# A change to a kernel

A Trainium2 kernel in Tile for eight cores. Each change is traced through the code before it is run; then its result is given, and at the end why.

## The inputs

From the reference program:

~~~python
D_MODEL = 2048
BATCH = 1
SEQ = 256
DEPTH = 1
ATTN_WIDTH = D_MODEL // 2
CONV_WIDTH = D_MODEL - ATTN_WIDTH
HEAD_DIM = 128
N_HEADS = ATTN_WIDTH // HEAD_DIM
IN_COLS = 3 * ATTN_WIDTH + 2 * CONV_WIDTH
BLOCK = 256
TOP_BLOCKS = 3
Q_CHUNK = 16
CONV_K = 31
N_BUCKETS = 32
MAX_DISTANCE = 128
N_GROUPS = 4
EXPERTS_PER_GROUP = 8
N_EXPERTS = N_GROUPS * EXPERTS_PER_GROUP
EXPERT_TOP_K = 2
D_EXPERT = 256
PLE_DIM = 256
ALPHA = (2 * DEPTH) ** 0.25
BETA = (8 * DEPTH) ** -0.25
LN_EPS = 1e-5
kernel_name = "hymba_moba_conformer_hmoe_deepnorm"
_drawn_inputs = setup_float32
def setup_float32(seed: int = 0) -> dict:
    key = jax.random.key(0)
    ks = jax.random.split(key, 24)
    f32 = jnp.float32
    nrm = lambda k, shape, s: jax.random.normal(k, shape, f32) * s
    return {
        "x": nrm(ks[0], (BATCH, SEQ, D_MODEL), 1.0),
        "p": nrm(ks[1], (DEPTH, BATCH, SEQ, PLE_DIM), 1.0),
        "w_in": nrm(ks[2], (DEPTH, D_MODEL, IN_COLS), D_MODEL ** -0.5),
        "conv_w": nrm(ks[3], (DEPTH, CONV_K, CONV_WIDTH), CONV_K ** -0.5),
        "conv_b": nrm(ks[4], (DEPTH, CONV_WIDTH), 0.02),
        "conv_ln_g": 1.0 + nrm(ks[5], (DEPTH, CONV_WIDTH), 0.02),
        "conv_ln_b": nrm(ks[6], (DEPTH, CONV_WIDTH), 0.02),
        "w_out": nrm(ks[7], (DEPTH, ATTN_WIDTH + CONV_WIDTH, D_MODEL), BETA * D_MODEL ** -0.5),
        "rel_bias": nrm(ks[8], (N_BUCKETS, N_HEADS), 0.5),
        "ln1_g": 1.0 + nrm(ks[9], (DEPTH, D_MODEL), 0.02),
        "ln1_b": nrm(ks[10], (DEPTH, D_MODEL), 0.02),
        "router_g_w": nrm(ks[11], (DEPTH, D_MODEL, N_GROUPS), D_MODEL ** -0.5),
        "router_g_b": nrm(ks[12], (DEPTH, N_GROUPS), 0.01),
        "router_e_w": nrm(ks[13], (DEPTH, D_MODEL, N_EXPERTS), D_MODEL ** -0.5),
        "router_e_b": nrm(ks[14], (DEPTH, N_EXPERTS), 0.01),
        "expert_w_gu": nrm(ks[15], (DEPTH, N_EXPERTS, D_MODEL, 2 * D_EXPERT), D_MODEL ** -0.5),
        "expert_w_down": nrm(ks[16], (DEPTH, N_EXPERTS, D_EXPERT, D_MODEL), BETA * D_EXPERT ** -0.5),
        "ln2_g": 1.0 + nrm(ks[17], (DEPTH, D_MODEL), 0.02),
        "ln2_b": nrm(ks[18], (DEPTH, D_MODEL), 0.02),
        "ple_w": nrm(ks[19], (DEPTH, PLE_DIM, D_MODEL), 0.5 * PLE_DIM ** -0.5),
        "ple_gate_w": nrm(ks[20], (DEPTH, D_MODEL, D_MODEL), D_MODEL ** -0.5),
    }
def setup_float32(seed=0):
    import zlib
    import numpy as np
    out = dict(_drawn_inputs(seed))
    spreads = {}
    factors = {'conv_b': 3.532,
     'conv_ln_g': 6.003,
     'conv_ln_b': 5.896,
     'router_g_b': 6.491,
     'router_e_b': 5.383,
     'ln2_g': 2.909,
     'ln2_b': 2.928}
    for name, (base, spread) in spreads.items():
        noise = np.random.default_rng([zlib.crc32(name.encode()), seed]).standard_normal(out[name].shape)
        drawn = base * np.exp(spread * noise) if base else spread * noise
        out[name] = __import__('jax').numpy.asarray(drawn.astype(out[name].dtype))
    for name, factor in factors.items():
        out[name] = (out[name] * factor).astype(out[name].dtype)
    return out
def setup_inputs():
    return {k: jnp.asarray(v).astype(jnp.bfloat16) for k, v in setup_float32(0).items()}
~~~

## The kernel

This version passes the check below.

~~~python
import math
import numpy as np
from concourse import mybir
import concourse.bass as bass
from concourse.libnrt import logical_to_physical_core_id, CoreAddress
from concourse.replica_groups import get_dma_mask_from_physical
BF = mybir.dt.bfloat16
F32 = mybir.dt.float32
I32 = mybir.dt.int32
ALU = mybir.AluOpType
ACT = mybir.ActivationFunctionType
AX = mybir.AxisListType.X
MESH = ("core_a", "core_b", "hbm")
GROUPS = [list(range(8))]
ALPHA = 2.0 ** 0.25
EPS = 1e-5
NEG = -1e30
CAP = 64
def input_shard_spec():
    return {
        "conv_w": (None, None, MESH),
        "conv_b": (None, MESH),
        "conv_ln_g": (None, MESH),
        "conv_ln_b": (None, MESH),
        "rel_bias": (None, MESH),
        "expert_w_gu": (None, MESH, None, None),
        "expert_w_down": (None, MESH, None, None),
        "ple_w": (None, None, MESH),
        "ple_gate_w": (None, None, MESH),
    }
def _route(arm, rank):
    base = arm.logical - arm.logical % 8
    me = logical_to_physical_core_id(base + arm.logical % 8, arm.node_id_4)
    to = logical_to_physical_core_id(base + rank, arm.node_id_4)
    peer = CoreAddress.from_physical(to)
    return dict(pid=peer.pnc, routing_id=peer.rid, dma_engine_mask=get_dma_mask_from_physical(me, to))
def _engines_in(arm, rank):
    base = arm.logical - arm.logical % 8
    to = logical_to_physical_core_id(base + rank, arm.node_id_4)
    return sum(get_dma_mask_from_physical(logical_to_physical_core_id(base + r, arm.node_id_4), to).bit_count() for r in range(8) if r != rank)
def _bucket_onehot():
    n_b, max_d = 32, 128
    x = np.arange(384)
    r = 255 - x
    n = np.maximum(r, 0)
    half = n_b // 2
    nf = np.maximum(n, half).astype(np.float32)
    large = half + (np.log(nf / np.float32(half)) / np.float32(math.log(max_d / half)) * np.float32(n_b - half)).astype(np.int32)
    large = np.minimum(large, n_b - 1)
    b = np.where(n < half, n, large)
    oh = np.zeros((33, 384), np.float32)
    for i in range(384):
        if r[i] >= 0:
            oh[b[i], i] = 1.0
        else:
            oh[32, i] = 1.0
    return oh
def kernel(tc, ins, outs):
    nc = tc.nc
    V, S, T, G = nc.vector, nc.scalar, nc.tensor, nc.gpsimd
    onehot_dram = nc.inline_tensor(_bucket_onehot(), name="bucket_onehot")
    sync_dep = mybir.DependencyInfo(mybir.DependencyClass.Sync, mybir.DependencyReason.DATA)
    def send(cc, k, out, in_, **pattern):
        inc = cc.remote_dma_broadcast_einops(out, in_, remote_sem=cc.sems[k], **pattern)
        cc.wait_inc(cc.sems[k], inc, acquire=[out])
    with (
        tc.sbuf_pool(name="w", bufs=1) as wp,
        tc.sbuf_pool(name="c", bufs=1) as cp,
        tc.sbuf_pool(name="a", bufs=1) as ap,
        tc.sbuf_pool(name="t", bufs=4) as tp_,
        tc.sbuf_pool(name="b", bufs=6) as bp,
        tc.psum_pool(name="ps_mm", bufs=4) as pmm,
        tc.psum_pool(name="ps_sm", bufs=1) as psm,
        tc.psum_pool(name="ps_wm", bufs=1) as pwm,
        tc.psum_pool(name="ps_tp", bufs=2) as ptp,
    ):
        pid = nc.sync.partition_id()
        half_v = nc.vector.partition_id() & 1
        half_s = nc.scalar.partition_id() & 1
        mean_last = []
        def last_trigger():
            return [i for i in nc.cur_bb.bb.instructions if isinstance(i, mybir.InstRemoteDMABroadcastHostgenTriggerAnt)][-1]
        def rstd_of(sums, nm, m=1.0, r=None, behind=None):
            mean = ap.tile([128, 2], F32, name=nm + "_m")
            V.tensor_scalar(mean[:], sums[:, 0:2], 1.0 / m, None, op0=ALU.mult)
            v = ap.tile([128, 2], F32, name=nm + "_v")
            V.tensor_scalar(v[:], sums[:, 2:4], 1.0 / m, EPS, op0=ALU.mult, op1=ALU.add)
            for i in range(2):
                V.scalar_tensor_tensor(v[:, i:i + 1], mean[:, i:i + 1], mean[:, i:i + 1], v[:, i:i + 1], op0=ALU.mult, op1=ALU.subtract)
            last = V.tensor_scalar(v[:], v[:], -1.0, EPS, op0=ALU.mult, op1=ALU.max)
            r = ap.tile([128, 2], F32, name=nm + "_r") if r is None else r
            if behind is None:
                G.tensor_tensor(r[:, 0:2], v[:], nhalf[:], op=ALU.pow)
            else:
                with tc.issue_after(behind):
                    G.tensor_tensor(r[:, 0:2], v[:], nhalf[:], op=ALU.pow)
            mean_last.append(last)
            return mean, r
        wsrc = cp.tile([128, 128], BF, name="wsrc")
        V.memset(wsrc[:], 0.0)
        wps_ = pwm.tile([128, 512], F32, name="wm")
        def keep_clock(n, after=None, w=512):
            if after is None:
                for _ in range(n):
                    T.matmul(wps_[:, 0:w], wsrc[:], wsrc[:].unsqueeze(1).broadcast_to([128, w // 128, 128]), start=True, stop=True)
            else:
                with tc.issue_after(after.ins):
                    for _ in range(n):
                        T.matmul(wps_[:, 0:w], wsrc[:], wsrc[:].unsqueeze(1).broadcast_to([128, w // 128, 128]), start=True, stop=True)
        keep_clock(9)
        warm_act = cp.tile([1, 1], F32, name="warm_act")
        V.memset(warm_act[:], 0.0)
        S.activation(warm_act[:], warm_act[:], ACT.Tanh)
        diag = bp.tile([128, 31, 128], BF, name="diag", tag="big")
        xx = bp.tile([128, 2, 2048], BF, name="xx", tag="big")
        x = xx[:, 0, :].rearrange("p (i f) -> p i f", i=2)
        xT = xx[:, 1, :].rearrange("p (k t) -> p k t", k=8)
        paced = []
        def stream(out, in_, depth=4):
            d = nc.sync.dma_start(out=out, in_=in_)
            if len(paced) >= depth:
                tc.add_manual_dep(d.ins, paced[-depth].ins.name, sync_dep, reason="pace the weight stream")
            paced.append(d)
            return d
        def after(d, op):
            tc.add_manual_dep(d.ins, op.ins.name, sync_dep, reason="the exchange goes first")
        later = []
        cwt = cp.tile([31, 128], BF, name="cwt")
        S.dma_start(out=cwt[:], in_=ins["conv_w"][0])
        gu0 = wp.tile([128, 16, 512], BF, name="wgu0", tag="wgu0")
        S.dma_start(out=gu0[:, 0:2, :], in_=ins["expert_w_gu"][0, 0].rearrange("(k p) c -> p k c", p=128)[:, 0:2, :])
        relb = cp.tile([33, 1], BF, name="relb")
        V.memset(relb[:], NEG)
        S.dma_start(out=relb[0:32, :], in_=ins["rel_bias"][:, :])
        oh_f = tp_.tile([33, 384], F32, name="oh_f", tag="t2k")
        S.dma_start(out=oh_f[:], in_=onehot_dram[:])
        cbr = cp.tile([1, 128], BF, name="cbr")
        S.dma_start(out=cbr[:], in_=ins["conv_b"][:, :])
        for i in range(2):
            nc.sync.dma_start(out=x[:, i, :], in_=ins["x"][0, i * 128:(i + 1) * 128, bass.ds((pid & 1) * 1024, 1024)])
        wi = wp.tile([128, 5, 8, 256], BF, name="wi", tag="wdn")
        for j in (4, 3, 0, 1, 2):
            src = ins["w_in"][0, bass.ds((pid & 1) * 1024, 1024), bass.ds((pid & 6) * 128 + j * 1024, 256)].rearrange("(k p) c -> p k c", p=128)
            for kh in range(2):
                stream(wi[:, j, kh * 4:kh * 4 + 4], src[:, kh * 4:kh * 4 + 4])
        wo = wp.tile([128, 2, 2048], BF, name="wo", tag="wo")
        for r in (0, 1):
            for hh in range(2):
                d = stream(wo[:, r, hh * 1024:(hh + 1) * 1024], ins["w_out"][0, bass.ds(pid * 128 + r * 1024, 128), hh * 1024:(hh + 1) * 1024])
                if r == 0 and hh == 0:
                    wo_first = d
        cgb = cp.tile([1, 2, 128], BF, name="cgb")
        later.append(nc.sync.dma_start(out=cgb[:, 0, :], in_=ins["conv_ln_g"][:, :]))
        later.append(nc.sync.dma_start(out=cgb[:, 1, :], in_=ins["conv_ln_b"][:, :]))
        xown = ap.tile([128, 2, 256], BF, name="xown", tag="xown")
        for i in range(2):
            later.append(nc.sync.dma_start(
                out=xown[:, i, :],
                in_=ins["x"][0, bass.ds(pid * 16 + i * 128, 16), :].rearrange("a (q n) -> q a n", q=8),
            ))
        gu0_src = ins["expert_w_gu"][0, 0].rearrange("(k p) c -> p k c", p=128)
        def gu0_piece(k):
            stream(gu0[:, k * 2:(k + 1) * 2, :], gu0_src[:, k * 2:(k + 1) * 2, :])
        lnr = cp.tile([8, 4, 256], BF, name="lnr")
        for n, nm in enumerate(("ln1_g", "ln1_b")):
            later.append(nc.sync.dma_start(out=lnr[:, n, :], in_=ins[nm][0].rearrange("(q n) -> q n", q=8)))
        gu0_piece(1)
        wrg = cp.tile([128, 8, 8], BF, name="wrg")
        later.append(nc.sync.dma_start(out=wrg[:], in_=ins["router_g_w"][0].rearrange("(q f h) e -> f q (h e)", q=8, h=2)))
        wre = cp.tile([128, 8, 64], BF, name="wre")
        later.append(nc.sync.dma_start(out=wre[:], in_=ins["router_e_w"][0].rearrange("(q f h) e -> f q (h e)", q=8, h=2)))
        gu0_piece(2)
        pt_in = ap.tile([128, 2, 256], BF, name="pt_in")
        later.append(nc.sync.dma_start(out=pt_in[:], in_=ins["p"][0, 0].rearrange("(i p) f -> p i f", p=128)))
        rb = cp.tile([32, 36], BF, name="rb")
        gst = ap.tile([32, 128], BF, name="gst")
        small = [
            (rb[:, 0:4], ins["router_g_b"][0].partition_broadcast(32)),
            (rb[:, 4:36], ins["router_e_b"][0].partition_broadcast(32)),
            (lnr[:, 2, :], ins["ln2_g"][0].rearrange("(q n) -> q n", q=8)),
            (lnr[:, 3, :], ins["ln2_b"][0].rearrange("(q n) -> q n", q=8)),
            (gst[0:16, :], ins["ln2_g"][0].rearrange("(k p) -> k p", p=128)),
            (gst[16:32, :], ins["ln2_b"][0].rearrange("(k p) -> k p", p=128)),
        ]
        def load_small():
            if small:
                dst, src = small.pop(0)
                later.append(nc.sync.dma_start(out=dst, in_=src))
        gu0_piece(3)
        load_small()
        load_small()
        for k in range(4, 8):
            gu0_piece(k)
            if k > 4:
                load_small()
        wgu = [gu0]
        def load_gu(j):
            g = wp.tile([128, 16, 512], BF, name=f"wgu{j}", tag=f"wgu{j}")
            src = ins["expert_w_gu"][0, j].rearrange("(k p) c -> p k c", p=128)
            for k in range(8):
                if j == 2 and k == 4:
                    for kk in range(2):
                        stream(g[:, k * 2 + kk, :], src[:, k * 2 + kk, :])
                    continue
                if j == 1 and k == 5:
                    load_wple()
                stream(g[:, k * 2:(k + 1) * 2, :], src[:, k * 2:(k + 1) * 2, :])
                load_small()
            wgu.append(g)
        wple = wp.tile([128, 2, 256], BF, name="wple")
        mid = []
        def load_wple():
            mid.append(nc.sync.dma_start(out=wple[:], in_=ins["ple_w"][0].rearrange("(k p) c -> p k c", p=128)))
        for j in range(1, 3):
            load_gu(j)
        idb = cp.tile([128, 128], BF, name="idb")
        G.memset(idb[:], 1.0)
        G.affine_select(out=idb[:], in_=idb[:], pattern=[[-1, 128]], compare_op=ALU.is_equal, fill=0.0, base=0, channel_multiplier=1)
        flip = cp.tile([128, 128], BF, name="flip")
        G.memset(flip[:], 1.0)
        G.affine_select(out=flip[:], in_=flip[:], pattern=[[1, 128]], compare_op=ALU.is_equal, fill=0.0, base=-127, channel_multiplier=1)
        upper = cp.tile([128, 128], BF, name="upper")
        G.memset(upper[:], 1.0)
        G.affine_select(out=upper[:], in_=upper[:], pattern=[[1, 128]], compare_op=ALU.is_gt, fill=0.0, base=0, channel_multiplier=-1)
        ones_b = cp.tile([128, 128], BF, name="ones_b")
        G.memset(ones_b[:], 1.0)
        sel = cp.tile([128, 2, 32], BF, name="sel")
        G.memset(sel[:], 0.0)
        ft = cp.tile([16, 8, 16], BF, name="ft")
        G.memset(ft[:], 1.0)
        G.affine_select(out=ft[:], in_=ft[:], pattern=[[0, 8], [1, 16]], compare_op=ALU.is_equal, fill=0.0, base=0, channel_multiplier=-1)
        e8 = cp.tile([8, 8, 16], BF, name="e8")
        G.memset(e8[:], 1.0)
        G.affine_select(out=e8[:], in_=e8[:], pattern=[[1, 8], [0, 16]], compare_op=ALU.is_equal, fill=0.0, base=0, channel_multiplier=-1)
        nhalf = cp.tile([128, 2], F32, name="nhalf")
        G.memset(nhalf[:], -0.5)
        idf = cp.tile([128, 128], F32, name="idf")
        G.tensor_copy(idf[:], idb[:])
        iota_i = cp.tile([128, CAP], I32, name="iota_i")
        G.iota(iota_i[:], pattern=[[1, CAP]], base=1, channel_multiplier=0)
        iota_f = cp.tile([128, CAP], F32, name="iota_f")
        G.tensor_copy(iota_f[:], iota_i[:])
        oh_b = cp.tile([33, 384], BF, name="oh_b")
        G.tensor_copy(oh_b[:], oh_f[:])
        tps = [ptp.tile([128, 4, 256], BF, name="tp") for c in range(2)]
        for i in range(2):
            for k in range(8):
                x_tp = T.transpose(tps[k // 4][:, k % 4, i * 128:(i + 1) * 128], x[:, i, k * 128:(k + 1) * 128], idb[:])
            if i == 0:
                keep_clock(2, x_tp)
        for c in range(2):
            (V.tensor_copy if c == 0 else S.copy)(xT[:, c * 4:(c + 1) * 4, :], tps[c][:])
        cps = ptp.tile([128, 128], BF, name="tp")
        T.transpose(cps[:, 0:31], cwt[:], idb[0:31, 0:31])
        cparh = cp.tile([128, 31], F32, name="cparh")
        V.tensor_scalar(cparh[:], cps[:, 0:31], 0.5, None, op0=ALU.mult)
        bps_ = psm.tile([128, 512], F32, name="sm")
        T.matmul(bps_[:, 0:128], ft[:].rearrange("p q a -> p (q a)"), ft[:].rearrange("p q a -> p (q a)"), start=True, stop=True)
        blk = cp.tile([128, 128], F32, name="blk")
        V.tensor_scalar(blk[:], bps_[:, 0:128], 1.0 / 2048.0, None, op0=ALU.mult)
        for par in range(2):
            V.tensor_copy(sel[:, par, par * 16:par * 16 + 16], bps_[:, 0:16])
        bps = psm.tile([128, 512], F32, name="sm")
        T.matmul(bps[0:1, 0:384], relb[:], oh_b[:], start=True, stop=True)
        rv = cp.tile([1, 384], BF, name="rv")
        S.copy(rv[:], bps[0:1, 0:384])
        hank = cp.tile([128, 256], BF, name="hank")
        rva = rv[:]
        G.dma_start(out=hank[:], in_=bass.AP(tensor=rva.tensor, offset=rva.offset, ap=[list(rva.ap[0]), [1, 128], [1, 256]]))
        st_r = ap.tile([128, 8, 4], F32, name="st_r")
        cw = ap.tile([128, 2, 4], F32, name="cw")
        most8 = ap.tile([1, 8], F32, name="most8")
        pr_s = bp.tile([128, 5, 256], F32, name="pr_s", tag="big")
        pr_r = bp.tile([128, 5, 256], F32, name="pr_r", tag="big")
        mixr = bp.tile([128, 2, 8, 256], BF, name="mixr", tag="big")
        H = bp.tile([128, 8, 2, 256], BF, name="H", tag="big")
        with tc.collective(replica_groups=GROUPS, shared_outs=[pr_r[:], st_r[:], mixr[:], H[:], cw[:], most8[:]], sems=9) as ca:
            def project(j):
                ps = psm.tile([128, 512], F32, name="sm") if j == 2 else pmm.tile([128, 512], F32, name="mm")
                for b in range(2):
                    for k in range(8):
                        if j == 2:
                            T.matmul(ps[:, b * 256:(b + 1) * 256], xT[:, k, b * 128:(b + 1) * 128], wi[:, j, k, :], start=k == 0, stop=k == 7)
                        else:
                            T.matmul(ps[:, b * 256:(b + 1) * 256], wi[:, j, k, b * 128:(b + 1) * 128], xT[:, k, :], start=k == 0, stop=k == 7)
                return ps
            def block(ps, j, side):
                if j == 2:
                    return ps[:].rearrange("p (i c) -> p i c", i=2)[:, :, bass.ds(side * 128, 128)]
                return ps[:, bass.ds(side * 256, 256)]
            def view(t, j):
                return t[:, j, :].rearrange("p (i c) -> p i c", i=2) if j == 2 else t[:, j, :]
            def exchange(k, lo, hi):
                for arm in tc.SwitchCoreId([mybir.EngineType.Pool], n=128):
                    route = _route(arm, (arm.logical % 8) ^ 1)
                    assert route["dma_engine_mask"].bit_count() == 16
                    ca.remote_dma(pr_r[:, lo:hi], pr_s[:, lo:hi], remote_sem=ca.sems[k], **route)
                ca.wait_inc(ca.sems[k], 16, acquire=[pr_r[:, lo:hi]])
            scale_q = 128.0 ** -0.5
            gps = project(4)
            S.copy(view(pr_s, 4), block(gps, 4, 1 - half_s))
            aps = project(3)
            handed = S.copy(view(pr_s, 3), block(aps, 3, 1 - half_s))
            for d in [wo_first] + later:
                after(d, handed)
            for k in range(31):
                V.tensor_scalar(diag[:, k, :], idb[:], cparh[:, k:k + 1], None, op0=ALU.mult)
            exchange(5, 3, 5)
            qps = project(0)
            S.activation(view(pr_s, 0), block(qps, 0, 1 - half_s), ACT.Copy, scale=scale_q)
            kps = project(1)
            S.copy(view(pr_s, 1), block(kps, 1, 1 - half_s))
            exchange(6, 0, 2)
            th = tp_.tile([128, 256], F32, name="th", tag="t1k")
            V.tensor_tensor(th[:], block(gps, 4, half_v), view(pr_r, 4), op=ALU.add)
            S.activation(th[:], th[:], ACT.Tanh, scale=0.5)
            at_ = tp_.tile([128, 256], F32, name="at_", tag="t1k")
            V.tensor_tensor(at_[:], block(aps, 3, half_v), view(pr_r, 3), op=ALU.add)
            upad = ap.tile([128, 288], BF, name="upad")
            V.memset(upad[:, 0:30], 0.0)
            V.scalar_tensor_tensor(upad[:, 30:286], th[:], 1.0, at_[:], op0=ALU.add, op1=ALU.mult)
            yps = pmm.tile([128, 512], F32, name="mm")
            for i in range(2):
                for k in range(31):
                    T.matmul(yps[:, i * 128:(i + 1) * 128], upad[:, k + i * 128:k + i * 128 + 128], diag[:, k, :], start=k == 0, stop=False)
                last_mm = T.matmul(yps[:, i * 128:(i + 1) * 128], ones_b[0:1, :], cbr[:], start=False, stop=True)
            st_s = ap.tile([128, 4], F32, name="st_s")
            ysq = tp_.tile([128, 256], F32, name="ysq", tag="t1k")
            for i in range(2):
                V.tensor_reduce(st_s[:, i:i + 1], yps[:, i * 128:(i + 1) * 128], axis=AX, op=ALU.add)
                sq_op = S.activation(ysq[:, i * 128:(i + 1) * 128], yps[:, i * 128:(i + 1) * 128], ACT.Square, accum_out=st_s[:, 2 + i:3 + i])
            send(ca, 0, st_r[:], st_s[:], repeat="R p f -> S p R f")
            qT = ap.tile([128, 256], BF, name="qT")
            V.scalar_tensor_tensor(qT[:], block(qps, 0, half_v), scale_q, view(pr_r, 0), op0=ALU.mult, op1=ALU.add)
            kT = ap.tile([128, 256], BF, name="kT")
            k_op = V.tensor_tensor(kT[:], block(kps, 1, half_v), view(pr_r, 1), op=ALU.add)
            cgh = cp.tile([128, 2, 128], F32, name="cgh")
            cgp = ptp.tile([128, 512], F32, name="tp")
            with tc.issue_after(last_mm.ins):
                T.matmul(cgp[:, 0:256], ones_b[0:1, :], cgb[:].rearrange("p a c -> p (a c)"), start=True, stop=True)
            with tc.issue_after(sq_op.ins):
                S.activation(cgh[:].rearrange("p a c -> p (a c)"), cgp[:, 0:256], ACT.Copy, scale=0.5)
            probs = ap.tile([128, 2, 256], BF, name="probs", tag="probs")
            for i in range(2):
                w = 128 * (i + 1)
                sp = pmm.tile([128, 512], F32, name="mm")
                T.matmul(sp[:, 0:w], qT[:, i * 128:(i + 1) * 128], kT[:, 0:w], start=True, stop=False)
                qk_mm = T.matmul(sp[:, 0:w], flip[:], hank[:, 128 * (1 - i):128 * (1 - i) + w], start=False, stop=True)
                with tc.issue_after(sq_op.ins):
                    mx = ap.tile([128, 1], F32, name=f"mx{i}")
                    V.tensor_reduce(mx[:], sp[:, 0:w], axis=AX, op=ALU.max, negate=True)
                    pe = tp_.tile([128, 256], F32, name=f"pe{i}", tag="t1k")
                    sm = ap.tile([128, 1], F32, name=f"smx{i}")
                    S.activation(pe[:, 0:w], sp[:, 0:w], ACT.Exp, bias=mx[:], accum_out=sm[:])
                    rs = ap.tile([128, 1], F32, name=f"rs{i}")
                    V.reciprocal(rs[:], sm[:])
                    V.tensor_scalar(probs[:, i, 0:w], pe[:, 0:w], rs[:], None, op0=ALU.mult)
            with tc.issue_after(qk_mm.ins):
                vps = project(2)
            v_op = S.copy(view(pr_s, 2), block(vps, 2, 1 - half_s))
            after(paced[17], sq_op)
            for d in paced[18:22]:
                after(d, v_op)
            exchange(8, 2, 3)
            cst = ap.tile([128, 4], F32, name="cst")
            V.tensor_reduce(cst[:], st_r[:].rearrange("p r f -> p f r"), axis=AX, op=ALU.add)
            cmu, crs = rstd_of(cst, "cv", 1024.0)
            ptt = ptp.tile([128, 3, 128], BF, name="tp")
            for n, (i, jt) in enumerate(((0, 0), (1, 0), (1, 1))):
                ptt_tp = T.transpose(ptt[:, n, :], probs[:, i, jt * 128:(jt + 1) * 128], idb[:])
            keep_clock(16, ptt_tp, 256)
            yc = tp_.tile([128, 256], F32, name="yc", tag="t1k")
            yt = tp_.tile([128, 256], F32, name="yt", tag="t1k")
            ysl = ap.tile([128, 2, 128], BF, name="ysl")
            for i in range(2):
                V.scalar_tensor_tensor(yc[:, i * 128:(i + 1) * 128], yps[:, i * 128:(i + 1) * 128], cmu[:, i:i + 1], cgh[:, 0, :], op0=ALU.subtract, op1=ALU.mult)
            for i in range(2):
                yc_op = V.scalar_tensor_tensor(yc[:, i * 128:(i + 1) * 128], yc[:, i * 128:(i + 1) * 128], crs[:, i:i + 1], cgh[:, 1, :], op0=ALU.mult, op1=ALU.add)
            S.activation(yt[:], yc[:], ACT.Tanh)
            vt = ap.tile([128, 2, 128], BF, name="vt")
            with tc.issue_after(yc_op.ins):
              V.tensor_tensor(vt[:], block(vps, 2, half_v), view(pr_r, 2), op=ALU.add)
            pTt = ap.tile([128, 3, 128], BF, name="pTt")
            with tc.issue_after(yc_op.ins):
                V.tensor_copy(pTt[:], ptt[:])
            ops_ = pmm.tile([128, 512], F32, name="mm")
            T.matmul(ops_[:, 0:128], vt[:, 0, :], pTt[:, 0, :], start=True, stop=True)
            T.matmul(ops_[:, 128:256], vt[:, 0, :], pTt[:, 1, :], start=True, stop=False)
            pv_mm = T.matmul(ops_[:, 128:256], vt[:, 1, :], pTt[:, 2, :], start=False, stop=True)
            catT = ap.tile([128, 2, 256], BF, name="catT", tag="catT")
            cat_op = S.copy(catT[:, 0, :], ops_[:, 0:256])
            V.scalar_tensor_tensor(ysl[:].rearrange("p i c -> p (i c)"), yt[:], 1.0, yc[:], op0=ALU.add, op1=ALU.mult)
            ytp = ptp.tile([128, 256], BF, name="tp")
            for i in range(2):
                T.transpose(ytp[:, i * 128:(i + 1) * 128], ysl[:, i, :], idb[:])
            V.tensor_copy(catT[:, 1, :], ytp[:])
            mixs = bp.tile([128, 8, 2, 256], BF, name="mixs", tag="big")
            of = bp.tile([128, 2, 8, 256], BF, name="of", tag="big")
            n_ev = 0
            for i in range(2):
                for nb in range(4):
                    ps = pmm.tile([128, 512], F32, name="mm")
                    for r in range(2):
                        mix_mm = T.matmul(ps[:], catT[:, r, i * 128:(i + 1) * 128], wo[:, r, nb * 512:(nb + 1) * 512], start=r == 0, stop=r == 1)
                    mix_cp = (V.tensor_copy if n_ev % 2 == 0 else S.copy)(mixs[:, nb * 2:nb * 2 + 2, i, :], ps[:].rearrange("p (q n) -> p q n", q=2))
                    if n_ev == 3:
                        after(mid[0], mix_cp)
                    if n_ev == 6:
                        with tc.issue_after(mix_cp.ins):
                            V.memset(of[:], 0.0)
                    if n_ev == 7:
                        for d in paced[26:30]:
                            after(d, mix_cp)
                    n_ev += 1
                send(ca, 1 if i == 0 else 7, mixr[:, i], mixs[:, :, i, :], rearrange="R (S a) q f -> S (R a) q f", sizes={"a": 16, "q": 8})
            lnt = cp.tile([128, 4, 256], BF, name="lnt")
            for n in range(2):
                lnps = ptp.tile([128, 512], F32, name="tp")
                with tc.issue_after(mix_mm.ins):
                    T.matmul(lnps[:], e8[:].rearrange("p q a -> p (q a)"), lnr[:, n * 2:n * 2 + 2, :].rearrange("p g n -> p (g n)"), start=True, stop=True)
                with tc.issue_after(mix_cp.ins):
                    S.copy(lnt[:, n * 2:n * 2 + 2, :].rearrange("p g n -> p (g n)"), lnps[:])
            lnp = {nm: lnt[:, n, :] for n, nm in enumerate(("ln1_g", "ln1_b", "ln2_g", "ln2_b"))}
            keep_clock(15, pv_mm, 256)
            load_gu(3)
            wdn = wp.tile([128, 8, 2048], BF, name="wdn", tag="wdn")
            srd = ins["expert_w_down"][0].rearrange("j (k p) c -> p (j k) c", p=128)
            for nb in range(4):
                for jp in range(4):
                    stream(wdn[:, jp * 2:jp * 2 + 2, nb * 512:(nb + 1) * 512], srd[:, jp * 2:jp * 2 + 2, nb * 512:(nb + 1) * 512], 4 if nb < 3 else 7)
            wg = wp.tile([128, 16, 256], BF, name="wg", tag="wo")
            srg = ins["ple_gate_w"][0].rearrange("(k p) c -> p k c", p=128)
            for k in range(4):
                stream(wg[:, k * 4:(k + 1) * 4, :], srg[:, k * 4:(k + 1) * 4, :])
            def stats_of(pss, mm, resid, nm):
                st = ap.tile([128, 4], F32, name=nm + "st")
                z = tp_.tile([128, 2, 256], F32, name=nm + "z", tag="t2k")
                sq = tp_.tile([128, 2, 256], F32, name=nm + "sq", tag="t2k")
                for i in range(2):
                    V.scalar_tensor_tensor(z[:, i, :], resid[:, i, :], ALPHA, pss[i][:, 0:256], op0=ALU.mult, op1=ALU.add, accum_out=st[:, i:i + 1])
                    S.activation(sq[:, i, :], z[:, i, :], ACT.Square, accum_out=st[:, 2 + i:3 + i])
                sps = psm.tile([128, 512], F32, name="sm")
                smm = T.matmul(sps[:, 0:4], blk[:], st[:], start=True, stop=True)
                if nm == "l1":
                    keep_clock(10, mm, 128)
                    keep_clock(10, smm, 128)
                return z, sps
            h = ap.tile([128, 2, 256], F32, name="h")
            hb = ap.tile([128, 2, 256], BF, name="hb")
            pss = []
            for i in range(2):
                ps = pmm.tile([128, 512], F32, name="mm")
                for par in range(2):
                    for g in range(4):
                        l1_mm = T.matmul(ps[g * 32:(g + 1) * 32, 0:256], sel[:, par, :], mixr[:, i, 2 * g + par, :], start=par == 0, stop=par == 1, tile_position=(0, g * 32))
                pss.append(ps)
            z1, ms1 = stats_of(pss, l1_mm, xown, "l1")
            pT = ap.tile([128, 2, 256], BF, name="pT")
            pps = ptp.tile([128, 2, 256], BF, name="tp")
            for i in range(2):
                for k in range(2):
                  with tc.issue_after(l1_mm.ins):
                    T.transpose(pps[:, k, i * 128:(i + 1) * 128], pt_in[:, i, k * 128:(k + 1) * 128], idb[:])
            S.copy(pT[:], pps[:])
            pwp = psm.tile([128, 512], F32, name="sm")
            for i in range(2):
                for k in range(2):
                  with tc.issue_after(l1_mm.ins):
                    T.matmul(pwp[:, i * 256:(i + 1) * 256], pT[:, k, i * 128:(i + 1) * 128], wple[:, k, :], start=k == 0, stop=k == 1)
            pw = ap.tile([128, 2, 256], F32, name="pw")
            S.activation(pw[:].rearrange("p i n -> p (i n)"), pwp[:], ACT.Copy, scale=0.5)
            zg = tp_.tile([128, 2, 256], F32, name="zg", tag="t2k")
            for i in range(2):
                zg_op = G.tensor_tensor(zg[:, i, :], z1[:, i, :], lnp["ln1_g"], op=ALU.mult)
            mu1, r1 = rstd_of(ms1, "l1")
            nmu = ap.tile([128, 2], F32, name="nmu")
            V.tensor_scalar(nmu[:], mu1[:], -1.0, None, op0=ALU.mult)
            for i in range(2):
              with tc.issue_after(mean_last[-1].ins):
                V.scalar_tensor_tensor(zg[:, i, :], lnp["ln1_g"], nmu[:, i:i + 1], zg[:, i, :], op0=ALU.mult, op1=ALU.add)
            hsum = ap.tile([128, 2], F32, name="hsum")
            for i in range(2):
                V.scalar_tensor_tensor(h[:, i, :], zg[:, i, :], r1[:, i:i + 1], lnp["ln1_b"], op0=ALU.mult, op1=ALU.add, accum_out=hsum[:, i:i + 1])
            for i in range(2):
                hb_op = S.copy(hb[:, i, :], h[:, i, :])
            for d in paced[34:36]:
                after(d, hb_op)
            send(ca, 2, H[:].rearrange("p q i n -> p q (i n)"), hb[:].rearrange("p i n -> p (i n)"), repeat="R (q a) f -> S (R a) q f", sizes={"a": 16, "q": 8})
            wrb = cp.tile([128, 16, 36], F32, name="wrb")
            with tc.issue_after(zg_op.ins):
                G.tensor_copy(wrb[:, :, 0:4], wrg[:].rearrange("p q (h e) -> p (q h) e", h=2))
                G.tensor_copy(wrb[:, :, 4:36], wre[:].rearrange("p q (h e) -> p (q h) e", h=2))
            hps = ptp.tile([128, 512], F32, name="tp")
            for i in range(2):
                for hf in range(2):
                    c = hf * 2 + i
                    T.transpose(hps[:, c * 128:(c + 1) * 128], h[:, i, hf::2], idf[:])
            hT = tp_.tile([128, 2, 8, 2, 16], F32, name="hT", tag="t2k")
            for hf in range(2):
                (V.tensor_copy if hf == 0 else S.copy)(hT[:, hf].rearrange("p q i a -> p i q a"), hps[:, hf * 256:(hf + 1) * 256].rearrange("p (i q a) -> p i q a", i=2, q=8))
            lps = psm.tile([128, 512], F32, name="sm")
            n_mm = 0
            for hf in range(2):
                for q in range(8):
                    r_mm = T.matmul(lps[0:32, 0:36], hT[:, hf, q].rearrange("p i a -> p (i a)"), wrb[:, q * 2 + hf, :], start=n_mm == 0, stop=n_mm == 15)
                    n_mm += 1
            keep_clock(16, l1_mm, 128)
            keep_clock(23, r_mm, 256)
            lg = ap.tile([32, 36], F32, name="lg")
            V.tensor_tensor(lg[:], lps[0:32, 0:36], rb[:], op=ALU.add)
            ngm = ap.tile([32, 1], F32, name="ngm")
            V.tensor_reduce(ngm[:], lg[:, 0:4], axis=AX, op=ALU.max, negate=True)
            eg = ap.tile([32, 4], F32, name="eg")
            sg = ap.tile([32, 1], F32, name="sg")
            S.activation(eg[:], lg[:, 0:4], ACT.Exp, bias=ngm[:], accum_out=sg[:])
            gneg = ap.tile([32, 4], F32, name="gneg")
            V.tensor_scalar(gneg[:], lg[:, 0:4], ngm[:], -NEG, op0=ALU.add, op1=ALU.mult)
            le = ap.tile([32, 4, 8], F32, name="le")
            V.tensor_tensor(le[:], lg[:, 4:36].rearrange("p (g e) -> p g e", g=4), gneg[:].unsqueeze(2).broadcast_to([32, 4, 8]), op=ALU.add)
            le2 = le[:].rearrange("p g e -> p (g e)")
            t8 = ap.tile([32, 8], F32, name="t8")
            V.max(t8[:], le2)
            ee = ap.tile([32, 1], F32, name="ee")
            S.activation(ee[:], t8[:, 0:1], ACT.Exp, scale=-1.0, bias=t8[:, 1:2])
            m1 = ap.tile([32, 32], F32, name="m1")
            V.tensor_scalar(m1[:], le2, t8[:, 0:1], None, op0=ALU.is_equal)
            m2 = ap.tile([32, 32], F32, name="m2")
            V.tensor_scalar(m2[:], le2, t8[:, 1:2], None, op0=ALU.is_equal)
            den = ap.tile([32, 1], F32, name="den")
            V.scalar_tensor_tensor(den[:], ee[:], 1.0, sg[:], op0=ALU.add, op1=ALU.mult)
            V.reciprocal(den[:], den[:])
            top = V.scalar_tensor_tensor(m1[:], m2[:], ee[:], m1[:], op0=ALU.mult, op1=ALU.add)
            for d in paced[36:40]:
                after(d, top)
            c1 = ap.tile([32, 32], F32, name="c1")
            V.tensor_scalar(c1[:], m1[:], den[:], None, op0=ALU.mult)
            send(ca, 3, cw[:], c1[:], rearrange="R (i a) (S j) -> S (R a) i j", sizes={"i": 2, "a": 16, "j": 4})
            msk = ap.tile([128, 2, 4], BF, name="msk")
            V.tensor_scalar(msk[:], cw[:], 0.0, None, op0=ALU.is_gt)
            cps2 = psm.tile([128, 512], F32, name="sm")
            T.matmul(cps2[:, 0:4], upper[:], msk[:, 0, :], start=True, stop=True)
            T.matmul(cps2[:, 4:8], upper[:], msk[:, 1, :], start=True, stop=False)
            T.matmul(cps2[:, 4:8], ones_b[:], msk[:, 0, :], start=False, stop=True)
            T.matmul(cps2[:, 8:12], ones_b[:], msk[:, 0, :], start=True, stop=False)
            cps_mm = T.matmul(cps2[:, 8:12], ones_b[:], msk[:, 1, :], start=False, stop=True)
            pos = ap.tile([128, 8], F32, name="pos")
            V.scalar_tensor_tensor(pos[:], cps2[:, 0:8], 1.0, msk[:].rearrange("p i j -> p (i j)"), op0=ALU.add, op1=ALU.mult)
            most = ap.tile([1, 1], F32, name="most")
            V.tensor_reduce(most[:], cps2[0:1, 8:12], axis=AX, op=ALU.max)
            keep_clock(4, cps_mm, 256)
            send(ca, 4, most8[:], most[:], repeat="R p f -> S p (R f)")
        P = ap.tile([128, 8, CAP], BF, name="P")
        xg = bp.tile([128, 16, 256], BF, name="xg", tag="big")
        yb = bp.tile([128, 2, 4, 512], BF, name="yb", tag="big")
        fs = bp.tile([128, 8, 2, 256], BF, name="fs", tag="big")
        PT = ap.tile([128, 4, 128], BF, name="PT")
        aths = [ap.tile([128, 2, CAP], F32, name=f"ath{j}") for j in range(4)]
        avs = [ap.tile([128, 2, CAP], F32, name=f"av{j}") for j in range(4)]
        acts = [ap.tile([128, 2, CAP], BF, name=f"at{j}") for j in range(4)]
        def Pi(t, i, st):
            return t[:, i * 4 + st * 2:i * 4 + st * 2 + 2, :].rearrange("p j s -> p (j s)")
        def Pall(t, i):
            return t[:, i * 4:(i + 1) * 4, :].rearrange("p j s -> p (j s)")
        gcol = cp.tile([128, 16], F32, name="gcol")
        gcb = cp.tile([128, 32], BF, name="gcb")
        def gate_up(PT, acts, fill):
            for i in range(2):
                V.tensor_tensor(P[:, i * 4:i * 4 + 4], pos[:, i * 4:i * 4 + 4].unsqueeze(2).broadcast_to([128, 4, CAP]), iota_f[:].unsqueeze(1).broadcast_to([128, 4, CAP]), op=ALU.is_equal)
            PW = ap.tile([128, 8, CAP], BF, name="PW", tag="PW")
            G.tensor_tensor(PW[:], P[:], cw[:].rearrange("p i j -> p (i j)").unsqueeze(2).broadcast_to([128, 8, CAP]), op=ALU.mult)
            for kb in range(8):
                ps = pmm.tile([128, 512], F32, name="mm")
                for kk in range(2):
                    k = kb * 2 + kk
                    for i in range(2):
                        T.matmul(ps[:, kk * 256:(kk + 1) * 256], H[:, k // 2, i, (k % 2) * 128:(k % 2 + 1) * 128], Pall(P, i), start=i == 0, stop=i == 1)
                (V.tensor_copy if kb % 2 == 0 else S.copy)(xg[:, kb * 2:(kb + 1) * 2, :].rearrange("p k s -> p (k s)"), ps[:])
            for j in range(4):
                gp = pmm.tile([128, 4, CAP], F32, name="mm")
                if j == 0:
                    T.matmul(gp[:].rearrange("p f s -> p (f s)"), wsrc[:], wsrc[:].unsqueeze(1).broadcast_to([128, 2, 128]), start=True, stop=False)
                    for k in range(16):
                        for ft_ in range(4):
                            T.matmul(gp[:, ft_, :], wgu[j][:, k, ft_ * 128:(ft_ + 1) * 128], xg[:, k, j * CAP:(j + 1) * CAP], start=False, stop=k == 15 and ft_ == 3)
                else:
                    for ft_ in range(4):
                        for k in range(16):
                            gu_mm = T.matmul(gp[:, ft_, :], wgu[j][:, k, ft_ * 128:(ft_ + 1) * 128], xg[:, k, j * CAP:(j + 1) * CAP], start=k == 0, stop=k == 15)
                S.activation(aths[j][:], gp[:, 0:2, :], ACT.Tanh, scale=0.5)
                V.scalar_tensor_tensor(avs[j][:], aths[j][:], 1.0, gp[:, 0:2, :], op0=ALU.add, op1=ALU.mult)
                V.tensor_tensor(acts[j][:], avs[j][:], gp[:, 2:4, :], op=ALU.mult)
                if j == 1:
                    tps = ptp.tile([128, 4, 128], BF, name="tp")
                    for st in range(2):
                        for i in range(2):
                            with tc.issue_after(gu_mm.ins):
                                T.transpose(tps[:, st * 2 + i, :], Pi(PW, i, st), idb[:])
                    V.tensor_copy(PT[:], tps[:])
                if j == 1 and fill:
                    gtp = ptp.tile([128, 32], BF, name="tp")
                    with tc.issue_after(gu_mm.ins):
                        T.transpose(gtp[:], gst[:], idb[0:32, 0:32])
                    V.tensor_copy(gcol[:], gtp[:, 0:16])
                    V.tensor_copy(gcb[:], gtp[:])
                    hsp = psm.tile([128, 512], F32, name="sm")
                    with tc.issue_after(gu_mm.ins):
                        T.matmul(hsp[:, 0:2], blk[:], hsum[:], start=True, stop=True)
                    V.tensor_copy(hsum[:], hsp[:, 0:2])
                    for i in range(2):
                        V.tensor_scalar(h[:, i, :], h[:, i, :], hsum[:, i:i + 1], None, op0=ALU.subtract)
        def down(nb, acts, y):
            for st in range(2):
                ps = pmm.tile([128, 512], F32, name="mm")
                for k in range(2):
                    for jj in range(2):
                        j = st * 2 + jj
                        T.matmul(ps[jj * CAP:(jj + 1) * CAP, :], acts[j][:, k, :], wdn[:, j * 2 + k, nb * 512:(nb + 1) * 512], start=k == 0, stop=k == 1, tile_position=(0, jj * CAP))
                if st == 0:
                    V.tensor_scalar(y(st, nb), ps[:], 0.5, None, op0=ALU.mult)
                else:
                    S.activation(y(st, nb), ps[:], ACT.Copy, scale=0.5)
        def combine(nb, PT, y, accumulate):
            for i in range(2):
                ps = pmm.tile([128, 512], F32, name="mm")
                for st in range(2):
                    mm = T.matmul(ps[:], PT[:, st * 2 + i, :], y(st, nb), start=st == 0, stop=st == 1)
                dst = fs[:, nb * 2:nb * 2 + 2, i, :]
                src = ps[:].rearrange("p (q n) -> p q n", q=2)
                if accumulate:
                    V.tensor_tensor(dst, src, dst, op=ALU.add)
                else:
                    (V.tensor_copy if i == 0 else S.copy)(dst, src)
            return mm
        def y_main(st, nb):
            return yb[:, st, nb, :]
        gate_up(PT, acts, True)
        fr = bp.tile([128, 4, 2, 512], BF, name="fr", tag="big")
        def to_owners(cb, k, dst, nb):
            inc = cb.remote_dma_broadcast_einops(dst[:, nb], fs[:, nb * 2:nb * 2 + 2].rearrange("p q i n -> p q (i n)"), remote_sem=cb.sems[k], rearrange="R (S a) q f -> S (R a) q f", sizes={"a": 16, "q": 2})
            return inc
        gwc = ap.tile([128, 256], F32, name="gwc")
        cbc = ap.tile([128, 256], F32, name="cbc")
        with tc.collective(replica_groups=GROUPS, shared_outs=[fr[:]], sems=4) as cb:
            incs = []
            down(0, acts, y_main)
            for nb in range(4):
                if nb < 3:
                    down(nb + 1, acts, y_main)
                f_mm = combine(nb, PT, y_main, False)
                incs.append(to_owners(cb, nb, fr, nb))
            after(paced[-1], f_mm)
            cbp = pmm.tile([128, 512], F32, name="mm")
            with tc.issue_after(f_mm.ins):
                for kk in range(12):
                    for hh in range(2):
                        T.matmul(cbp[hh * 64:(hh + 1) * 64, 0:256], gcb[:, hh * 16 + kk:hh * 16 + kk + 1].broadcast_to([128, 64]), wg[:, kk, :], start=kk == 0, stop=False, tile_position=(0, hh * 64))
            keep_clock(4, f_mm)
            for nb in range(4):
                cb.wait_inc(cb.sems[nb], incs[nb], acquire=[fr[:, nb]])
        gT = yb[:].rearrange("p s b f -> p (s b f)").rearrange("p (i r f) -> p i r f", i=2, r=8)
        h2c = ap.tile([128, 2, 256], BF, name="h2c")
        rst = ap.tile([128, 4], F32, name="rst")
        h2b = ap.tile([128, 2, 256], BF, name="h2b")
        h2T = ap.tile([128, 2, 16, 2, 8], BF, name="h2T", tag="catT")
        late = [mybir.EngineType.PE, mybir.EngineType.DVE, mybir.EngineType.Activation, mybir.EngineType.Pool, mybir.EngineType.SP]
        fr2 = of[:].rearrange("p i r n -> p (i r n)").rearrange("p (b q f) -> p b q f", b=4, q=2)
        def finish(cd, k, again):
            nm = "l3" if again else "l2"
            pss = [pmm.tile([128, 512], F32, name="mm") for i in range(2)]
            for nb in range(4):
                for i in range(2):
                    for q in range(2):
                        l2_mm = T.matmul(pss[i][nb * 32:(nb + 1) * 32, 0:256], sel[:, q, :], (fr2 if again else fr)[:, nb, q, i * 256:(i + 1) * 256], start=q == 0, stop=q == 1, tile_position=(0, nb * 32))
            if not again:
                with tc.issue_after(l2_mm.ins):
                    for kk in range(12, 16):
                        for hh in range(2):
                            T.matmul(cbp[hh * 64:(hh + 1) * 64, 0:256], gcb[:, hh * 16 + kk:hh * 16 + kk + 1].broadcast_to([128, 64]), wg[:, kk, :], start=False, stop=kk == 15, tile_position=(0, hh * 64))
            z2, ms2 = stats_of(pss, l2_mm, h, nm)
            for i in range(2):
                tp2 = ptp.tile([128, 2, 128], F32, name="tp")
                for hf in range(2):
                    l2_tp = T.transpose(tp2[:, hf, :], z2[:, i, hf * 128:(hf + 1) * 128], idf[:])
                h2T_op = V.tensor_tensor(h2T[:, i].rearrange("p a h q -> p h q a"), tp2[:].rearrange("p h (q a) -> p h q a", q=8), gcol[:].rearrange("p (q h) -> p h q", h=2).unsqueeze(3).broadcast_to([128, 2, 8, 16]), op=ALU.mult)
                send(cd, k + i, gT[:, i], h2T[:, i].rearrange("p a h q -> p (a h q)"), repeat="R p f -> S p R f")
            if not again:
                keep_clock(6, l2_tp, 256)
                for hh in range(2):
                    S.activation(gwc[hh * 64:(hh + 1) * 64, :], cbp[0:64, 0:256], ACT.Copy, scale=-1.0)
                    S.copy(cbc[hh * 64:(hh + 1) * 64, :], cbp[64:128, 0:256])
            rm = ap.tile([128, 4], F32, name="rm" + nm)
            trig = last_trigger()
            with tc.issue_after(h2T_op.ins):
                mu2, _ = rstd_of(ms2, nm, 1.0, rm, trig)
            V.tensor_tensor(rm[:, 2:4], mu2[:], rm[:, 0:2], op=ALU.mult)
            send(cd, k + 2, rst[:], rm[0:16, :], repeat="R a i -> S (R a) i")
            for i in range(2):
                with tc.issue_after(mean_last[-1].ins):
                    V.scalar_tensor_tensor(z2[:, i, :], z2[:, i, :], mu2[:, i:i + 1], lnp["ln2_g"], op0=ALU.subtract, op1=ALU.mult)
                V.scalar_tensor_tensor(h2b[:, i, :], z2[:, i, :], rm[:, i:i + 1], lnp["ln2_b"], op0=ALU.mult, op1=ALU.add)
            send(cd, k + 3, h2c[:].rearrange("p i n -> p (i n)"), h2b[:].rearrange("p i n -> p (i n)"), rearrange="R (S a) f -> S (R a) f", sizes={"a": 16})
            base = tp_.tile([128, 2, 256], F32, name="base", tag="t2k")
            for i in range(2):
                gv = gT[:, i].rearrange("p r (a h q) -> p (r a) h q", h=2, q=8)
                V.scalar_tensor_tensor(base[:, i, :], gwc[:], rst[:, 2 + i:3 + i], cbc[:], op0=ALU.mult, op1=ALU.add)
                parts = ((0, 256),) if i == 0 else ((0, 128), (128, 128))
                for lo, w in parts:
                    c = slice(lo, lo + w)
                    dst = hb[:, i, c] if again else of[:, i, 0, c]
                    ps = pmm.tile([128, 512], F32, name="mm")
                    for kk in range(16):
                        T.matmul(ps[:, 0:w], gv[:, :, kk % 2, kk // 2], wg[:, kk, c], start=kk == 0, stop=kk == 15)
                    tg = tp_.tile([128, 256], F32, name=f"tg{i}", tag="t1k")
                    first = V.scalar_tensor_tensor(tg[:, 0:w], ps[:, 0:w], rst[:, i:i + 1], base[:, i, c], op0=ALU.mult, op1=ALU.add)
                    if i == 1 and lo == 0 and not again:
                        tc.add_manual_dep(first.ins, prev_o.ins.name, mybir.DependencyInfo(mybir.DependencyClass.NoSync, mybir.DependencyReason.DATA), reason="finish the first half first")
                    S.activation(tg[:, 0:w], tg[:, 0:w], ACT.Tanh, scale=0.5)
                    V.scalar_tensor_tensor(tg[:, 0:w], tg[:, 0:w], 1.0, pw[:, i, c], op0=ALU.add, op1=ALU.mult)
                    prev_o = V.tensor_tensor(dst, tg[:, 0:w], h2c[:, i, c], op=ALU.add)
                if again:
                    dst = xg[:].rearrange("p k s -> p (k s)").rearrange("p (i r n) -> p i r n", i=2, r=8)[:, i]
                    send(cd, k + 4 + i, dst, hb[:, i, :], repeat="R p f -> S p R f")
                    nc.sync.dma_start(out=outs[0][0, i * 128:(i + 1) * 128, :], in_=dst.rearrange("p r n -> p (r n)"))
                    continue
                for arm in tc.SwitchCoreId([mybir.EngineType.Pool], n=128):
                    r = arm.logical % 8
                    if r == 0:
                        cd.wait_inc(cd.sems[k + 4 + i], _engines_in(arm, 0), acquire=[of[:, i]])
                    else:
                        cd.remote_dma(of[:, i, r, :], of[:, i, 0, :], remote_sem=cd.sems[k + 4 + i], **_route(arm, 0))
                with tc.If(pid == 0):
                    nc.sync.dma_start(out=outs[0][0, i * 128:(i + 1) * 128, :], in_=of[:, i].rearrange("p r n -> p (r n)"))
        all_most = ap.tile([1, 1], F32, name="all_most")
        V.tensor_reduce(all_most[:], most8[:], axis=AX, op=ALU.max)
        most_i = ap.tile([1, 1], I32, name="most_i")
        V.tensor_copy(most_i[:], all_most[:])
        with tc.collective(replica_groups=GROUPS, shared_outs=[gT[:], h2c[:], of[:], rst[:], xg[:]], sems=13) as cd:
            finish(cd, 0, False)
            most_v = nc.values_load(most_i[:], engines=late, min_val=0, max_val=256)
            with tc.If(most_v > CAP):
                V.memset(fs[:], 0.0)
                with tc.For_i(0, 256 // CAP):
                    gate_up(PT, acts, False)
                    for nb in range(4):
                        down(nb, acts, y_main)
                        combine(nb, PT, y_main, True)
                    V.tensor_scalar(pos[:], pos[:], -float(CAP), None, op0=ALU.add)
                total = 0
                for nb in range(4):
                    total += to_owners(cd, 12, fr2, nb)
                cd.wait_inc(cd.sems[12], total, acquire=[of[:]])
                finish(cd, 6, True)
~~~

## The check

Each version is built for the chip and then run in the instruction-level simulator with its race detector on. The run must end, and the outputs must be finite and agree with the reference within bounds. A version can fail by a data race, a semaphore race, a deadlock, NaN or inf, wrong values, a read of memory that it has not written, or a refusal by the build. The simulator fills memory that was never written with NaN and refuses most reads of bytes that still belong to an earlier tile. Tile gives a tile its slot at its first write; tiles of one tag take their slots in the order in which the code first writes them, while other ready work may be reordered; a deadlock over slots is found when the kernel is built.

## Change 1, to the kernel above

~~~diff
--- before.py
+++ after.py
@@ -544,9 +544,10 @@
             T.matmul(cps2[:, 8:12], ones_b[:], msk[:, 0, :], start=True, stop=False)
             cps_mm = T.matmul(cps2[:, 8:12], ones_b[:], msk[:, 1, :], start=False, stop=True)
             pos = ap.tile([128, 8], F32, name="pos")
-            V.scalar_tensor_tensor(pos[:], cps2[:, 0:8], 1.0, msk[:].rearrange("p i j -> p (i j)"), op0=ALU.add, op1=ALU.mult)
+            V.scalar_tensor_tensor(pos[:], cps2[:, 0:8], 41.0, msk[:].rearrange("p i j -> p (i j)"), op0=ALU.add, op1=ALU.mult)
             most = ap.tile([1, 1], F32, name="most")
             V.tensor_reduce(most[:], cps2[0:1, 8:12], axis=AX, op=ALU.max)
+            V.tensor_scalar(most[:], most[:], 40.0, None, op0=ALU.add)
             keep_clock(4, cps_mm, 256)
             send(ca, 4, most8[:], most[:], repeat="R p f -> S p (R f)")
         P = ap.tile([128, 8, CAP], BF, name="P")
~~~

### Trace

1. Hunk by hunk.
 - `pos` hunk: the immediate 1.0 becomes 41.0. It touches `pos` [128, 8] F32, `cps2` columns 0 to 7 in PSUM, and `msk`.
 - `most` hunk: a new in-place `V.tensor_scalar` adds 40.0 to `most` [1, 1], which `send(ca, 4, ...)` then broadcasts into `most8`. No new tile, tag or semaphore.

2. Are the operands legal? The `pos` instruction still reads one PSUM input and one SBUF input. The new add is SBUF to SBUF on VectorE with fp32 immediates. It reads `most` written one line earlier by `tensor_reduce`; the Trainium skill's VectorE page says a same-engine read-after-write is not safe by itself, and Tile inserts that wait from the tracked dependency. The send reads the same tile after it. This closes.

3. What do the slots become? A chosen token of rank 0 has `(0 + 41) * 1` = 41, rank 10 has 51, rank 23 has 64, rank 24 has 65. An unchosen token stays 0. `iota_f` is 1..64, so the first `gate_up` serves ranks 0 to 23 only. Columns 1 to 40 of `P` are all zero, hence zero `xg`, tanh(0) = 0 and zero `acts`: finite, and `PW` selects nothing from them.

4. Is the guard consistent? `most_v > CAP` becomes count + 40 > 64, so count ≥ 25. Exactly then some position exceeds 64. The `values_load` maximum of 256 would need a count above 216. There are 256 tokens × 2 choices over 32 experts, mean 16; the largest of 32 counts is plausibly 25 or more. The page gives no count, so entry is likely rather than certain. With at most 24 the normal path gives unchanged results.

5. If entered, are the values right? `fs` is cleared. Trip 0 takes positions 1..64, trip 1 takes 65..128 after `pos` drops by 64, and trip 3 takes 193..256. Position 0 becomes -64, -128, -192 and never matches. `combine(..., True)` adds to `fs`. `h` was centred once under `fill=True` and is not centred again. `wgu`, `wdn`, `wg`, `cw`, `gwc` and `cbc` are not overwritten in between. Values close.

6. Do the big slots hold? Six slots, and `H` is read again in the loop, so it stays live; `fr` needs a different freed slot, such as that of `mixs`. The remaining live ones are `of`, `xg`, `yb`, `fs`: six in all. Closed by the tracked last access.

7. Are the second exchanges ordered across cores? `gT`, `rst`, `h2c` and `xg` are rewritten by a peer only after its `cd.wait_inc(cd.sems[12], total, ...)`. That needs this core's four `to_owners`, which follow its loop and its earlier reads. `sems[12]` has one wait, for the full total. Those close.

8. `fr2` is a view of `of`, and `to_owners(cd, 12, fr2, nb)` writes it on every peer. What tells the sender that the receiver is done with `of`? On core 0 the first `finish` reads all of `of[:, i]` in `nc.sync.dma_start(out=outs[0]...)`. On another core r, VectorE writes `of[:, i, 0, c]` and a remote DMA reads it.

9. The last thing any nonzero core receives before its fallback is `gT`, `rst` and `h2c`, sent by core 0 before it forms `of` or starts the output DMA. The `gate_up`, `down`, `combine` loop has no remote wait. The k+4+i increments go only to core 0. So core 3's write of `fr2` into core 0 follows nothing that follows core 0's output read. `of` is listed in `shared_outs` once, for the whole collective; no later readiness signal appears in the printed lines. The loop's length makes the overlap improbable in time, but time is not an order. The arrivals of core r's `of[:, i, r, :]` on core 0 and core 3's `fr2` write there are likewise unordered.

10. Weighing: arithmetic, slots and guard are sound. The riskiest access is the fallback's remote write into `of`, met only if a count reaches 25. Passing remains possible if the branch is skipped or the collective orders a second write itself. The forecast is a data race on `of`, narrowly ahead of a pass.

Verdict before the run: it fails with a data race (chance of passing: 46 in 100).

### Result

The version failed with a data race.

~~~text
concourse.bass_interp.WorkerRaceCondition: Worker process crashed during simulation: 1 (exit code 1), 2 (exit code 1), 3 (exit code 1), 4 (exit code 1), 5 (exit code 1), 6 (exit code 1), 7 (exit code 1), 8 (exit code 1)
Worker 1 raised bass_rust.RaceCondition: Multi-core race on of_979: prior op issued by core 0, current op issued by core 2 (detected on core 0)
WRITE(of_979) without proper synchronization with prior op READ(of_979) that updates DMAHW1_88 to 192, but this WRITE only waited on DMAHW1_88 >= 176. The prior op is SDMA packets on HWDGE queue of SP (qSPDynamicHW) engines 0,1,2,3,4,5,6,7,8,9,10,11,12,13,14,15 (#84 on engine 0).
Prior Instruction I-1989 :  SP DMACopy wait:S[DVE_88]>=149 out=[dt.bfloat16@out_set:[[2048, 128], [1, 2048]]] in=[dt.bfloat16@of_979_set:[[4096, 128], [1, 2048]]] queue=qSPDynamicHW mode=Copy oob_is_err=True cce_op=AluOpType.bypass single_packet=False ant_dge_precooked=True  update:S[DMAHW1_88]+=16 layer=timed_kernel
Current Instruction I-2606 :  PL RemoteDMABroadcastHostgenTriggerAnt out=[dt.bfloat16@of_979_set:[[4096, 128], [1, 1024]]] in=[dt.bfloat16@fs_1272_set:[[4096, 128], [1, 1024]]] contiguous_bytes=2048 remote_sem=104 remote_sem_name=collective_3_88 local_sem_update=SyncUpdate(sync_type='semaphore', id=136, ant_name='DMAHOSTGEN2_88', update_mode='sem-add-imm', update_value=16, update_reg=None) src_stride_d=4194304 src_stride_i=262144 src_stride_j=0 dst_stride_s=4194304 dst_stride_i=262144 dst_stride_j=0 dim_i=16 dim_j=1 dst_shared=False cce=0 cce_dtype=0 replica_group_size=8 port_peer_only=False   [cut]
Prior Instruction Traceback:
File "kernel.py", line 739, in kernel
finish(cd, 0, False)
File "kernel.py", line 733, in finish
nc.sync.dma_start(out=outs[0][0, i * 128:(i + 1) * 128, :], in_=of[:, i].rearrange("p r n -> p (r n)"))
~~~

## Trying a fix

Steps 8 and 9 found this. Core 2's `to_owners` write of `fs` into `of_979` (I-2606) waited only for `DMAHW1_88 >= 176`; core 0's output read, I-1989, brings 192. The trigger's line is cut. `fr` is free: every peer's reads precede the `gT` this core receives.

~~~diff
--- before.py
+++ after.py
@@ -665,5 +665,4 @@
         h2T = ap.tile([128, 2, 16, 2, 8], BF, name="h2T", tag="catT")
         late = [mybir.EngineType.PE, mybir.EngineType.DVE, mybir.EngineType.Activation, mybir.EngineType.Pool, mybir.EngineType.SP]
-        fr2 = of[:].rearrange("p i r n -> p (i r n)").rearrange("p (b q f) -> p b q f", b=4, q=2)
         def finish(cd, k, again):
             nm = "l3" if again else "l2"
@@ -672,5 +671,5 @@
                 for i in range(2):
                     for q in range(2):
-                        l2_mm = T.matmul(pss[i][nb * 32:(nb + 1) * 32, 0:256], sel[:, q, :], (fr2 if again else fr)[:, nb, q, i * 256:(i + 1) * 256], start=q == 0, stop=q == 1, tile_position=(0, nb * 32))
+                        l2_mm = T.matmul(pss[i][nb * 32:(nb + 1) * 32, 0:256], sel[:, q, :], fr[:, nb, q, i * 256:(i + 1) * 256], start=q == 0, stop=q == 1, tile_position=(0, nb * 32))
             if not again:
                 with tc.issue_after(l2_mm.ins):
@@ -736,5 +735,5 @@
         most_i = ap.tile([1, 1], I32, name="most_i")
         V.tensor_copy(most_i[:], all_most[:])
-        with tc.collective(replica_groups=GROUPS, shared_outs=[gT[:], h2c[:], of[:], rst[:], xg[:]], sems=13) as cd:
+        with tc.collective(replica_groups=GROUPS, shared_outs=[gT[:], h2c[:], of[:], rst[:], xg[:], fr[:]], sems=13) as cd:
             finish(cd, 0, False)
             most_v = nc.values_load(most_i[:], engines=late, min_val=0, max_val=256)
@@ -749,5 +748,5 @@
                 total = 0
                 for nb in range(4):
-                    total += to_owners(cd, 12, fr2, nb)
-                cd.wait_inc(cd.sems[12], total, acquire=[of[:]])
+                    total += to_owners(cd, 12, fr, nb)
+                cd.wait_inc(cd.sems[12], total, acquire=[fr[:]])
                 finish(cd, 6, True)
~~~

The fallback no longer writes `of`, and each core sends `gT` only after its matmuls have read `fr`, so the second writes into `fr` follow those reads. `H`, `of`, `xg`, `yb`, `fs` and `fr` still fill exactly six slots, and the count on `sems[12]` is unchanged. The risks are `fr` standing in `shared_outs` of two collectives, and a fault in the second `finish` or its output DMA that the first race hid. A pass is more likely than not. Chance of passing: 73 in 100.

The patched version passed the check.

The run confirms that the fallback's second exchange through `fr` is ordered; it did not run on a chip. The patch cures the fault: the write into `of` is gone, and with it step 9's second suspicion, the late pieces of `of`. It gives up no part of the change. `fr` now has to stay live through the fallback. No run tested the addition to `shared_outs` alone.

## Why change 1 failed

The rule is the message's: a peer's write must be ordered after the prior read's completion, on whichever core that read runs. The `wait_inc` on `sems[12]` cannot supply this: it holds the receiving core's later accesses of `of`, not the peer's write. The same lines stand in the passing kernel, protected because the branch was not taken.

The second `finish` writes `outs[0]` again, so a torn first read, the pair that the message names, would be overwritten. The same missing order also leaves the first `finish`'s writes into `of`, by a slow core's VectorE or by its late remote DMA into core 0, free to land over the second exchange's data. By the printed code, that could spoil the final output; it was not run.

The trace in hindsight. The forecast was right. Steps 8 and 9 decided it, with core 2 where the trace named core 3. The result settles the doubts of steps 4 and 10: the branch was entered, and the collective adds no ordering of its own that covers this write. Step 4 rested on an estimate of the counts, and step 6's slot of `mixs` on a guess. Step 9's second suspicion, the late `of[:, i, r, :]` arrivals, is not named by the message.

To carry over. When a kernel can write a peer's buffer again, trace the owner's last read or write of that buffer and look for a signal that is ordered after its completion and that the sender has waited for, directly or through other cores, before the new write. If there is none, one way out is a buffer whose last use already precedes such a signal.
